# A change to a kernel

A Trainium2 kernel in Tile for eight cores. Each change is traced through the code before it is run; then its result is given, and at the end why.

## The inputs

From the reference program:

~~~python
D_MODEL = 1024
BATCH = 1
SEQ = 256
DEPTH = 2
EPS = 1e-6
D_FF = 4 * D_MODEL
CONV_CH = D_MODEL // 2
CONV_WIDTH = 31
ATTN_HEAD_DIM = 64
ATTN_HEADS = (D_MODEL // 2) // ATTN_HEAD_DIM
ATTN_WIDTH = ATTN_HEADS * ATTN_HEAD_DIM
MOBA_BLOCK = 256
MOBA_TOP_K = 3
MOBA_Q_CHUNK = 32
AB_IN_WIDTH = 2 * CONV_CH + 3 * ATTN_WIDTH
AB_OUT_WIDTH = CONV_CH + ATTN_WIDTH
LRU_WIDTH = D_MODEL
LRU_HEADS = 8
LRU_BLOCK = LRU_WIDTH // LRU_HEADS
LRU_CONV_WIDTH = 4
LRU_C = 8.0
N_EVEN = (DEPTH + 1) // 2
N_ODD = DEPTH // 2
kernel_name = "hybrid_conformer_moba_rglru_block"
_drawn_inputs = setup_float32
def setup_float32(seed: int = 0) -> dict:
    key = jax.random.key(0)
    ks = iter(jax.random.split(key, 32))
    f32 = jnp.float32
    def nrm(shape, fan_in):
        return jax.random.normal(next(ks), shape, f32) * (fan_in ** -0.5)
    def gain(shape):
        return 1.0 + 0.02 * jax.random.normal(next(ks), shape, f32)
    def bias(shape):
        return 0.01 * jax.random.normal(next(ks), shape, f32)
    x = jax.random.normal(next(ks), (BATCH, SEQ, D_MODEL), f32)
    a_c = jax.random.uniform(next(ks), (N_ODD, LRU_WIDTH), f32, 0.9, 0.999)
    a_base = a_c ** (1.0 / LRU_C)
    lam = jnp.log(a_base) - jnp.log1p(-a_base)
    return {
        "x": x,
        "mix_norm": gain((DEPTH, D_MODEL)),
        "mlp_norm": gain((DEPTH, D_MODEL)),
        "w_up": nrm((DEPTH, D_MODEL, D_FF), D_MODEL),
        "w_down": nrm((DEPTH, D_FF, D_MODEL), D_FF),
        "ab_w_in": nrm((N_EVEN, D_MODEL, AB_IN_WIDTH), D_MODEL),
        "ab_conv_w": nrm((N_EVEN, CONV_WIDTH, CONV_CH), CONV_WIDTH),
        "ab_ln_g": gain((N_EVEN, CONV_CH)),
        "ab_ln_b": bias((N_EVEN, CONV_CH)),
        "ab_w_out": nrm((N_EVEN, AB_OUT_WIDTH, D_MODEL), AB_OUT_WIDTH),
        "c_w_in": nrm((N_ODD, D_MODEL, 2 * LRU_WIDTH), D_MODEL),
        "c_conv_w": nrm((N_ODD, LRU_CONV_WIDTH, LRU_WIDTH), LRU_CONV_WIDTH),
        "c_conv_b": bias((N_ODD, LRU_WIDTH)),
        "c_w_r": nrm((N_ODD, LRU_HEADS, LRU_BLOCK, LRU_BLOCK), LRU_BLOCK),
        "c_b_r": bias((N_ODD, LRU_HEADS, LRU_BLOCK)),
        "c_w_i": nrm((N_ODD, LRU_HEADS, LRU_BLOCK, LRU_BLOCK), LRU_BLOCK),
        "c_b_i": bias((N_ODD, LRU_HEADS, LRU_BLOCK)),
        "c_lambda": lam,
        "c_w_out": nrm((N_ODD, LRU_WIDTH, D_MODEL), LRU_WIDTH),
        "final_norm": gain((D_MODEL,)),
    }
def setup_float32(seed=0):
    import zlib
    import numpy as np
    out = dict(_drawn_inputs(seed))
    spreads = {}
    factors = {'mix_norm': 2.85,
     'ab_ln_g': 14.1,
     'ab_ln_b': 27.884,
     'c_conv_b': 23.405,
     'c_b_r': 64.0,
     'c_b_i': 81.824,
     'final_norm': 23.476,
     'mlp_norm': 5.207}
    for name, (base, spread) in spreads.items():
        noise = np.random.default_rng([zlib.crc32(name.encode()), seed]).standard_normal(out[name].shape)
        drawn = base * np.exp(spread * noise) if base else spread * noise
        out[name] = __import__('jax').numpy.asarray(drawn.astype(out[name].dtype))
    for name, factor in factors.items():
        out[name] = (out[name] * factor).astype(out[name].dtype)
    return out
def setup_inputs():
    return {k: jnp.asarray(v).astype(jnp.bfloat16) for k, v in setup_float32(0).items()}
~~~

## The kernel

This version passes the check below. Lines that stand in the diff are not repeated here, as marked.

~~~python
from concourse import mybir
import concourse.bass as bass
from concourse.masks import make_identity
AF = mybir.ActivationFunctionType
OP = mybir.AluOpType
AX = mybir.AxisListType
BF = mybir.dt.bfloat16
F32 = mybir.dt.float32
MESH = ("core_a", "core_b", "hbm")
GROUPS = [list(range(8))]
EPS = 1e-6
LOG_SET = "natural_log_exp_and_others"
def input_shard_spec():
    return {
        "w_up": (None, None, MESH),
        "w_down": (None, MESH, None),
        "ab_conv_w": (None, None, MESH),
        "ab_w_out": (None, None, "hbm"),
        "c_w_out": (None, None, "hbm"),
        "c_conv_w": (None, None, MESH),
        "c_conv_b": (None, MESH),
        "c_w_r": (None, MESH, None, None),
        "c_b_r": (None, MESH, None),
        "c_w_i": (None, MESH, None, None),
        "c_b_i": (None, MESH, None),
        "c_lambda": (None, MESH),
    }
def kernel(tc, ins, outs):
    with tc.sbuf_pool(name="sb", bufs=1) as sb, tc.psum_pool(name="ps", bufs=1) as psp:
        with tc.manual_schedule():
            body(tc, ins, outs, sb, psp)
def body(tc, ins, outs, sb, psp):
    nc = tc.nc
    V, S, P, T = nc.vector, nc.scalar, nc.gpsimd, nc.tensor
    out = outs[0]
    def st(shape, dt, name):
        return sb.tile(shape, dt, name=name)
    def bank(shape, dt, b, name):
        return psp.tile(shape, dt, name=name, tag="bank%d" % b)
    xs = st([128, 2, 1024], BF, "xs")
    nc.sync.dma_start(out=xs[:, 0, :], in_=ins["x"][0, 0:128, :])
    nc.scalar.dma_start(out=xs[:, 1, :], in_=ins["x"][0, 128:256, :])
# ... lines 43 to 50 stand in the diff
    half = pid % 2
    pidv = nc.vector.partition_id()
    halfv = pidv % 2
    win = st([128, 8, 5, 64], BF, "win")
# ... lines 55 to 61 stand in the diff
    xo = st([64, 512], BF, "xo")
    nc.sync.dma_start(out=xo[:], in_=ins["x"][0, bass.ds((pid // 2) * 64, 64), bass.ds(half * 512, 512)])
    wo0 = st([128, 8, 512], BF, "wo0")
    for h in (1, 0):
        for q in range(2):
            nc.sync.dma_start(
                out=wo0[:, 4 * h + 2 * q : 4 * h + 2 * q + 2, :],
                in_=ins["ab_w_out"][0, 512 * h : 512 * h + 512, :].rearrange("(p b) c -> p b c", b=4)[:, 2 * q : 2 * q + 2, :],
            )
    prC = st([8, 128], BF, "prC")
    nc.sync.dma_start(out=prC[0:4, :], in_=ins["c_conv_w"][0])
    for r, nm in ((4, "c_conv_b"), (7, "c_lambda")):
        nc.sync.dma_start(out=prC[r : r + 1, :], in_=ins[nm][:, :])
    for r, nm in ((5, "c_b_r"), (6, "c_b_i")):
        nc.sync.dma_start(out=prC[r : r + 1, :], in_=ins[nm][:, 0, :])
    wup = [st([128, 8, 512], BF, "wup%d" % i) for i in range(2)]
    wdn = [st([128, 4, 1024], BF, "wdn%d" % i) for i in range(2)]
    cwi = st([128, 8, 2, 128], BF, "cwi")
    wri = st([128, 2, 128], BF, "wri")
    wo1 = st([128, 8, 512], BF, "wo1")
    gf = st([128, 256], BF, "gf")
    gate_n = [0]
    def gate(t):
        P.memset(t, 0.0)
    def load_up(i, k0):
        nc.sync.dma_start(out=wup[i][:, k0 : k0 + 2, :], in_=ins["w_up"][i, 128 * k0 : 128 * k0 + 256, :].rearrange("(k p) c -> p k c", p=128))
    def load_dn(i, f):
        nc.sync.dma_start(out=wdn[i][:, f, :], in_=ins["w_down"][i, 128 * f : 128 * f + 128, :])
    def load_cwi():
        csrc = ins["c_w_in"][0].rearrange("(k p) (g c) -> p k g c", p=128, g=2)
        for g in (1, 0):
            for q in range(2):
                nc.sync.dma_start(out=cwi[:, 4 * q : 4 * q + 4, g, :], in_=csrc[:, 4 * q : 4 * q + 4, g, bass.ds(pid * 128, 128)])
        nc.sync.dma_start(out=wri[:, 0, :], in_=ins["c_w_r"][0, 0])
        nc.sync.dma_start(out=wri[:, 1, :], in_=ins["c_w_i"][0, 0])
    def load_wo1():
        for q in range(4):
            nc.sync.dma_start(out=wo1[:, 2 * q : 2 * q + 2, :], in_=ins["c_w_out"][0, 256 * q : 256 * q + 256, :].rearrange("(r p) c -> p r c", p=128))
    def load_gf():
        for q in range(4):
            nc.sync.dma_start(
                out=gf[32 * q : 32 * q + 32, :],
                in_=ins["final_norm"][256 * q : 256 * q + 256].partition_broadcast(32),
            )
    zc = st([64, 4, 2, 64], BF, "zc")
    ya = st([64, 4, 2, 64], BF, "ya")
# ... lines 108 to 114 stand in the diff
    cx = st([128, 4, 8, 2, 32], BF, "cx")
    r2 = st([128, 32], F32, "r2")
    rb2 = st([128, 8, 32], F32, "rb2")
# ... lines 118 to 124 stand in the diff
        cx_sems = cc.sems[len(shared) - 1 :]
        def send(dst, src, pat, kind="rearrange", **kw):
            send_to(dst[:], sem_of[id(dst)], src, pat, kind, **kw)
        def send_to(dst, s, src, pat, kind="rearrange", **kw):
            inc = cc.remote_dma_broadcast_einops(dst, src, remote_sem=s, **{kind: pat}, **kw)
            cc.wait_inc(s, inc, acquire=[dst])
        idb = st([128, 128], BF, "idb")
        make_identity(nc, idb[:])
        onesb = st([128, 128], BF, "onesb")
        V.memset(onesb[:], 1.0)
        wrm = st([128, 512], BF, "wrm")
        V.memset(wrm[:], 0.0)
        nwarm = [0]
        def warm(n, cols=256):
            nwarm[0] += 1
            pwm = bank([128, 512], F32, 7, "pwm%d" % nwarm[0])
            for _ in range(n):
                T.matmul(pwm[:, 0:cols], onesb[:], wrm[:, 0:cols], start=True, stop=True)
        epst = st([128, 1], F32, "epst")
        V.memset(epst[:], EPS)
        nhalf = st([128, 2], F32, "nhalf")
        V.memset(nhalf[:], -0.5)
        quart = st([128, 1], F32, "quart")
        V.memset(quart[:], 0.25)
        stab = st([128, 8], F32, "stab")
        for h in range(8):
            V.memset(stab[:, h : h + 1], 2.0 ** -(h + 1))
        slope = st([128, 1], F32, "slope")
        V.tensor_copy(slope[:], stab[:, bass.ds(pidv, 1)])
        idf = st([128, 128], F32, "idf")
        V.tensor_copy(idf[:], idb[:])
        id2 = st([128, 64], F32, "id2")
        V.tensor_scalar(id2[0:64, :], idf[0:64, 0:64], 0.5, None, op0=OP.mult)
        V.tensor_scalar(id2[64:128, :], idf[64:128, 64:128], 0.5, None, op0=OP.mult)
        dist = st([128, 384], F32, "dist")
        P.iota(dist[:, 0:128], [[1, 128]], base=0, channel_multiplier=-1, allow_small_or_imprecise_dtypes=True)
        P.iota(dist[:, 128:384], [[1, 256]], base=-128, channel_multiplier=-1, allow_small_or_imprecise_dtypes=True)
        bias0 = st([128, 384], BF, "bias0")
        V.tensor_scalar(bias0[:], dist[:], slope[:], None, op0=OP.mult)
        bias = st([128, 384], BF, "bias")
        P.affine_select(bias[:, 0:128], bias0[:, 0:128], [[-1, 128]], OP.is_ge, -1e30, base=0, channel_multiplier=1)
        P.affine_select(bias[:, 128:384], bias0[:, 128:384], [[-1, 256]], OP.is_ge, -1e30, base=128, channel_multiplier=1)
        onesf = st([128, 128], F32, "onesf")
        P.memset(onesf[:], 1.0)
        onel = st([128, 128], BF, "onel")
        P.memset(onel[:], 1.0 / 512)
        z2 = st([128, 288], BF, "z2")
# ... lines 172 to 226 stand in the diff
            T.matmul(pvg[:], win[:, k, 0:2, :], xt[:, k, :], start=(n == 0), stop=(n == 7))
        prb = bank([128, 256], F32, 6, "prb")
        for i in range(2):
            T.matmul(prb[:, 128 * i : 128 * i + 128], onesf[:], dg[:, i, :], start=True, stop=True)
        rbx = st([128, 256], F32, "rbx")
        S.copy(rbx[:], prb[:])
        pqk = bank([128, 256], F32, 4, "pqk")
        for k in range(8):
            T.matmul(pqk[:], win[:, k, 2:4, :], xt[:, k, :], start=(k == 0), stop=(k == 7))
        psc = bank([128, 384], F32, 5, "psc")
        gt = st([64, 256], F32, "gt")
        V.tensor_tensor(gt[:], pvg[64:128, :], rbx[64:128, :], op=OP.mult)
        S.activation(gt[:], gt[:], AF.Tanh, scale=0.5)
        vt = st([64, 256], F32, "vt")
        V.tensor_tensor(vt[:], pvg[0:64, :], rbx[0:64, :], op=OP.mult)
        qT = st([64, 256], BF, "qT")
        kT = st([64, 256], BF, "kT")
        for h in range(2):
            hs_ = slice(128 * h, 128 * h + 128)
            V.scalar_tensor_tensor(z2[0:64, 30 + 128 * h : 158 + 128 * h], gt[:, hs_], 1.0, vt[:, hs_], op0=OP.add, op1=OP.mult)
            V.scalar_tensor_tensor(z2[64:128, 29 + 128 * h : 157 + 128 * h], gt[:, hs_], 1.0, vt[:, hs_], op0=OP.add, op1=OP.mult)
        V.scalar_tensor_tensor(qT[:], pqk[0:64, :], 0.125, rbx[0:64, :], op0=OP.mult, op1=OP.mult)
        V.tensor_tensor(kT[:], pqk[64:128, :], rbx[64:128, :], op=OP.mult)
        T.matmul(psc[:, 0:128], idb[:], bias[:, 0:128], start=True, stop=False, skip_group_check=True)
        T.matmul(psc[:, 128:384], idb[:], bias[:, 128:384], start=False, stop=False, skip_group_check=True)
        pv = bank([128, 2, 64], F32, 2, "pv")
        for i in range(2):
            for k in range(8):
                T.matmul(pv[:, i, :], xt[:, k, 128 * i : 128 * i + 128], win[:, k, 4, :], start=(k == 0), stop=(k == 7))
        vb = st([128, 2, 64], BF, "vb")
# ... lines 257 to 262 stand in the diff
            a = src[:].rearrange("p (s t) -> p s t", s=2).unsqueeze(2).broadcast_to([64, 2, 2, 64])
            if eng is S:
                S.copy(d, a)
            else:
                V.tensor_copy(d, a)
        for h in range(2):
            for j in range(16):
                T.matmul(pcv[h][:], dd[:, j, :], z2[:, 128 * h + 2 * j : 128 * h + 2 * j + 128], start=(j == 0), stop=(j == 15))
            dup_half(zc, pcv[h], h, (V, S)[h])
        T.matmul(psc[:, 128:384], qT[:, 128:256], kT[:], start=False, stop=True, skip_group_check=True)
# ... lines 273 to 279 stand in the diff
        rs = st([128, 2], F32, "rs")
        pe = st([128, 384], BF, "pe")
        sl = (slice(0, 128), slice(128, 384))
        for i in (1, 0):
            V.tensor_reduce(nmx[:, i : i + 1], psc[:, sl[i]], axis=AX.X, op=OP.max, negate=True)
            S.activation(pe[:, sl[i]], psc[:, sl[i]], AF.Exp, bias=nmx[:, i : i + 1], accum_out=sm[:, i : i + 1])
        warm(6)
        zsq = st([128, 4, 64], BF, "zsq")
        V.tensor_tensor(zsq[:], zcr[:], zcr[:], op=OP.mult)
        pst = bank([128, 2, 64], F32, 2, "pst")
        pst2 = bank([128, 64], F32, 6, "pst2")
        for b in range(4):
            T.matmul(pst[:, 0, :], onel[:], zcr[:, b, :], start=(b == 0), stop=(b == 3))
        for b in range(4):
# ... lines 294 to 300 stand in the diff
        rstd = st([128, 64], F32, "rstd")
        def bc_b(ap):
            return ap.unsqueeze(1).broadcast_to([128, 4, 64])
        def probs(i):
            V.tensor_scalar(pe[:, sl[i]], pe[:, sl[i]], rs[:, i : i + 1], None, op0=OP.mult)
# ... lines 306 to 311 stand in the diff
        V.tensor_tensor(var[:], pst2[:], var[:], op=OP.subtract)
        V.reciprocal(rs[:, 0:1], sm[:, 0:1])
        V.tensor_scalar(var[:], var[:], 0.0, None, op0=OP.max)
        probs(0)
# ... lines 316 to 386 stand in the diff
            for n in range(4):
                for f in range(4):
                    mm(f, n)
            x1 = own_x1(i)
            sq = st([128, 8, 32], BF, "sq1_%d" % i)
            P.tensor_tensor(sq[:], x1, x1, op=OP.mult)
            for f in range(4):
                for n in range(4, 8):
                    mm(f, n)
                rl = st([128, 256], F32, "rl%d_%d" % (i, f))
                S.activation(rl[:], pz[f][:], AF.Relu)
# ... lines 398 to 406 stand in the diff
                    pd[m] = bank([128, 256], F32, (0, 5, 7, 1, 3, 4, 6, 0)[m], "pd%d_%d" % (i, m))
                T.matmul(pd[m][:], wdn[i][:, f, 128 * m : 128 * m + 128], hid[f][:], start=(f == 0), stop=(f == 3))
            def evac(m):
                src = pd[m][:].rearrange("p (s t) -> p s t", s=8)
                dst = dn[i][m // 2][:, :, m % 2, :]
                if m % 2 == 0:
                    S.copy(dst, src)
                else:
                    V.tensor_copy(dst, src)
                    send(dr[i][m // 2], dn[i][m // 2][:], "R p S m t -> S p R m t")
            for f in range(4):
                for m in range(4):
                    mm(m, f)
# ... lines 420 to 425 stand in the diff
            V.tensor_tensor(xm[:], x1, bc_m(vv[:], 8), op=OP.mult)
            for m in range(4, 8):
                for f in range(4):
                    mm(m, f)
# ... lines 430 to 460 stand in the diff
        hid, x1, sq = up(0)
        lam = prCT[:, 7:8]
# ... lines 463 to 481 stand in the diff
            prCT[:, 0:4].unsqueeze(2).broadcast_to([128, 4, 128]),
            op=OP.mult,
        )
        sq2 = st([128, 8, 32], BF, "sq2")
        pxr = bank([128, 256], F32, 4, "pxr")
        pg = bank([128, 256], F32, 6, "pg")
        pm2 = bank([128, 32], F32, 0, "pm2")
        def cmm(p):
            for g, ps in ((1, pxr), (0, pg)):
                for k in (2 * p, 2 * p + 1):
                    T.matmul(ps[:], cwi[:, k, g, :], cx[:, p, :, k % 2, :], start=(k == 0), stop=(k == 7))
# ... lines 493 to 510 stand in the diff
        S.activation(r2[:], r2[:], AF.Exp, scale=-0.5)
        S.preload_act_table_set("exp_and_others")
        send(rb2, r2[:], "R p t -> S p R t", "repeat")
        gate(wo1[0:1, 0, 0:1])
        load_wo1()
        for k0 in (0, 4, 2, 6):
            load_up(1, k0)
        load_gf()
        cmm(1)
        cmm(2)
# ... lines 521 to 562 stand in the diff
            V.tensor_copy(
                res1[:, 2 * a : 2 * a + 2, :].rearrange("p m (r t) -> p m r t", r=2),
                cx[:, bass.ds(halfv * 2 + a, 1), bass.ds((pidv // 2) * 2, 2), :, :].rearrange("p o r m t -> p (o m) r t"),
            )
        for k in (0, 4, 2, 6):
            scale_up(1, k, V)
        for k in (1, 5, 3, 7):
            scale_up(1, k, S)
        warm(24)
        out_proj(1, wo1, lambda kt: ycr[:, kt, :], (range(8),), res1)
        gate(wdn[1][0:1, 0, 0:1])
        for f in range(4):
            load_dn(1, f)
        warm(8)
        hid, x3, sq3 = up(1)
        rq, xm = down(1, hid, x3, sq3, lambda m: None)
        pft = bank([128, 256], BF, 4, "pft")
        pms = bank([128, 1], F32, 6, "pms")
        sq4 = st([128, 8, 4, 32], BF, "sq4")
        x4 = st([128, 8, 32], BF, "x4")
        def fin_t(p):
            for mi in range(2):
                T.transpose(pft[32 * p : 32 * p + 32, 128 * mi : 128 * mi + 128], x4[:, 2 * p + mi, :], idb[:])
# ... lines 586 to 614 stand in the diff
~~~

## The check

Each version is built for the chip and then run in the instruction-level simulator with its race detector on. The run must end, and the outputs must be finite and agree with the reference within bounds. A version can fail by a data race, a semaphore race, a deadlock, NaN or inf, wrong values, a read of memory that it has not written, or a refusal by the build. The simulator fills memory that was never written with NaN and refuses most reads of bytes that still belong to an earlier tile. Tile gives a tile its slot at its first write; tiles of one tag take their slots in the order in which the code first writes them, while other ready work may be reordered; a deadlock over slots is found when the kernel is built.

## Change 1, to the kernel above

~~~diff
--- before.py
+++ after.py
@@ -43,8 +43,9 @@
     S.preload_act_table_set("exp_and_others")
     prA = st([16, 128], BF, "prA")
     nc.scalar.dma_start(out=prA[:], in_=ins["mix_norm"][:, :].rearrange("a (k p) -> (a k) p", p=128))
-    prB = st([32, 128], BF, "prB")
+    prB = st([16, 128], BF, "prB")
     V.memset(prB[:], 0.0)
+    prM = st([16, 128], BF, "prM")
     nc.scalar.dma_start(out=prB[0:15, :], in_=ins["ab_conv_w"][0, 0:30, :].rearrange("(j two) c -> j (two c)", two=2))
     nc.scalar.dma_start(out=prB[15:16, 0:64], in_=ins["ab_conv_w"][0, 30:31, :])
     pid = nc.sync.partition_id()
@@ -55,7 +56,7 @@
     wsrc = ins["ab_w_in"][0].rearrange("(k p) (g c) -> p k g c", p=128, g=5)
     for g in (1, 0, 2, 3, 4):
         nc.sync.dma_start(out=win[:, :, g, :], in_=wsrc[:, :, g, bass.ds(pid * 64, 64)])
-    nc.sync.dma_start(out=prB[16:32, :], in_=ins["mlp_norm"][:, :].rearrange("a (k p) -> (a k) p", p=128))
+    nc.sync.dma_start(out=prM[:], in_=ins["mlp_norm"][:, :].rearrange("a (k p) -> (a k) p", p=128))
     lnp = st([128, 2, 4], BF, "lnp")
     nc.sync.dma_start(out=lnp[:, 0, :], in_=ins["ab_ln_g"][0].rearrange("(p b) -> p b", b=4))
     nc.sync.dma_start(out=lnp[:, 1, :], in_=ins["ab_ln_b"][0].rearrange("(p b) -> p b", b=4))
@@ -108,7 +109,7 @@
     zcr = st([128, 4, 64], BF, "zcr")
     yar = st([128, 4, 64], BF, "yar")
     xg = [st([128, 4, 64], BF, "xg%d" % i) for i in range(2)]
-    hx = [[st([128, 8, 2, 64], BF, "hx%d_%d" % (i, p)) for p in range(2)] for i in range(2)]
+    hx = [[st([128, 8, 64], BF, "hx%d_%d" % (i, p)) for p in range(4)] for i in range(2)]
     dn = [[st([128, 8, 2, 32], BF, "dn%d_%d" % (i, p)) for p in range(4)] for i in range(2)]
     dr = [[st([128, 8, 2, 32], BF, "dr%d_%d" % (i, p)) for p in range(4)] for i in range(2)]
     x2b = st([128, 8, 32], BF, "x2b")
@@ -118,7 +119,7 @@
     yc = st([128, 4, 2, 64], BF, "yc")
     ycr = st([128, 8, 64], BF, "ycr")
     fo = st([128, 256], BF, "fo")
-    fr = [st([64, 8, 256], BF, "fr%d" % h) for h in range(2)]
+    fr = [st([32, 8, 256], BF, "fr%d" % q) for q in range(4)]
     shared = [zcr, yar, *hx[0], *hx[1], *dr[0], *dr[1], rb2, ycr, *fr, cx]
     with tc.collective(replica_groups=GROUPS, shared_outs=[t[:] for t in shared], sems=len(shared) + 3) as cc:
         sem_of = {id(t): s for t, s in zip(shared, cc.sems)}
@@ -172,55 +173,66 @@
         P.memset(z2[:], 0.0)
         xp = st([128, 260], BF, "xp")
         P.memset(xp[:], 0.0)
-        ssq = st([128, 2], F32, "ssq")
+        ssq = st([128, 3], F32, "ssq")
         junk0 = st([128, 1024], BF, "junk0")
         junk1 = st([128, 1024], BF, "junk1")
+        S.activation(junk0[:], xs[:, 0, :], AF.Square, scale=1.0 / 32, accum_out=ssq[:, 0:1])
+        S.activation(junk0[:, 0:512], xs[:, 1, 0:512], AF.Square, scale=1.0 / 32, accum_out=ssq[:, 1:2])
         V.scalar_tensor_tensor(
-            junk1[:], xs[:, 1, :], 1.0 / 1024, xs[:, 1, :], op0=OP.mult, op1=OP.mult, accum_out=ssq[:, 1:2]
+            junk1[:, 0:512], xs[:, 1, 512:1024], 1.0 / 1024, xs[:, 1, 512:1024], op0=OP.mult, op1=OP.mult, accum_out=ssq[:, 2:3]
         )
-        S.activation(junk0[:], xs[:, 0, :], AF.Square, scale=1.0 / 32, accum_out=ssq[:, 0:1])
+        rx = st([128, 2], F32, "rx")
+        sse = st([128, 2], F32, "sse")
+        P.tensor_tensor(sse[:, 0:1], ssq[:, 0:1], epst[:], op=OP.add)
+        P.tensor_tensor(rx[:, 0:1], sse[:, 0:1], nhalf[:, 0:1], op=OP.pow)
+        V.scalar_tensor_tensor(sse[:, 1:2], ssq[:, 1:2], EPS, ssq[:, 2:3], op0=OP.add, op1=OP.add)
+        P.tensor_tensor(rx[:, 1:2], sse[:, 1:2], nhalf[:, 0:1], op=OP.pow)
         pxb = [bank([128, 3, 256], BF, b, "px%d" % b) for b in (0, 1, 5)]
         def px(k):
             return pxb[k // 3][:, k % 3, :]
         warm(5)
         prAT = st([128, 16], F32, "prAT")
         ppa = bank([128, 16], BF, 2, "ppa")
-        prBT = st([128, 32], F32, "prBT")
-        ppb = bank([128, 32], BF, 6, "ppb")
-        for i in (1, 0):
+        prBT = st([128, 16], F32, "prBT")
+        ppb = bank([128, 16], BF, 4, "ppb")
+        for i in range(2):
             for k in range(8):
                 T.transpose(px(k)[:, 128 * i : 128 * i + 128], xs[:, i, 128 * k : 128 * k + 128], idb[:])
-            if i == 1:
+            if i == 0:
                 T.transpose(ppa[:], prA[:], idb[0:16, 0:16])
-                warm(1)
+        T.transpose(ppb[:], prB[:], idb[0:16, 0:16])
         V.tensor_copy(prAT[:], ppa[:])
+        V.tensor_copy(prBT[:], ppb[:])
+        warm(4)
         def gmix(a, k):
             return prAT[:, 8 * a + k : 8 * a + k + 1]
         xt = st([128, 8, 256], BF, "xt")
+        dg = st([128, 2, 128], F32, "dg")
         dve_k = (0, 1, 2, 6, 7)
         for k in range(8):
             if k in dve_k:
                 V.tensor_scalar(xt[:, k, :], px(k), gmix(0, k), None, op0=OP.mult)
             else:
                 S.activation(xt[:, k, :], px(k), AF.Copy, scale=gmix(0, k))
-            if k == 1:
-                V.tensor_scalar(ssq[:], ssq[:], EPS, None, op0=OP.add)
-                rx = st([128, 2], F32, "rx")
-                P.tensor_tensor(rx[:], ssq[:], nhalf[:], op=OP.pow)
-        T.transpose(ppb[:], prB[:], idb[0:32, 0:32])
-        V.tensor_copy(prBT[:], ppb[:])
-        dg = st([128, 2, 128], F32, "dg")
-        for i in range(2):
-            V.tensor_scalar(dg[:, i, :], idf[:], rx[:, i : i + 1], None, op0=OP.mult)
+            if k in (1, 2):
+                V.tensor_scalar(dg[:, k - 1, :], idf[:], rx[:, k - 1 : k], None, op0=OP.mult)
         dd = st([128, 16, 64], BF, "dd")
         P.tensor_tensor(
             dd[:],
             id2[:].unsqueeze(1).broadcast_to([128, 16, 64]),
-            prBT[:, 0:16].unsqueeze(2).broadcast_to([128, 16, 64]),
+            prBT[:].unsqueeze(2).broadcast_to([128, 16, 64]),
             op=OP.mult,
         )
         def gmlp(a, k):
-            return prBT[:, 16 + 8 * a + k : 16 + 8 * a + k + 1]
+            return prMT[:, 8 * a + k : 8 * a + k + 1]
+        prMT = st([128, 16], F32, "prMT")
+        def scale_w(w, k, g, eng):
+            if eng is S:
+                S.activation(w, w, AF.Copy, scale=g)
+            else:
+                eng.tensor_scalar(w, w, g, None, op0=OP.mult)
+        def scale_up(i, k, eng):
+            scale_w(wup[i][:, k, :], k, gmlp(i, k), eng)
         korder = (0, 3, 1, 4, 2, 5, 6, 7)
         pvg = bank([128, 256], F32, 3, "pvg")
         for n, k in enumerate(korder):
@@ -257,6 +269,16 @@
         for i in range(2):
             S.activation(vb[:, i, :], pv[:, i, :], AF.Copy, scale=rx[:, i : i + 1])
         S.preload_act_table_set(LOG_SET)
+        pxo = bank([128, 4, 64], BF, 1, "pxo")
+        for k in range(4):
+            T.transpose(pxo[:, k, :], xo[:, 128 * k : 128 * k + 128], idb[0:64, 0:64])
+        ppm = bank([128, 16], BF, 3, "ppm")
+        T.transpose(ppm[:], prM[:], idb[0:16, 0:16])
+        xres = st([128, 4, 64], F32, "xres")
+        S.copy(xres[:], pxo[:])
+        S.copy(prMT[:], ppm[:])
+        lnf = st([128, 2, 4], F32, "lnf")
+        S.copy(lnf[:], lnp[:])
         pcv = [bank([64, 128], F32, b, "pcv%d" % b) for b in (6, 0)]
         def dup_half(dst, src, h, eng):
             d = dst[:, 2 * h : 2 * h + 2, :, :]
@@ -273,7 +295,7 @@
         T.matmul(psc[:, 0:128], qT[:, 0:128], kT[:, 0:128], start=False, stop=True, skip_group_check=True)
         send(zcr, zc[:].rearrange("p s d t -> p (s d) t"), "R (a b) S t -> S (R a) b t", sizes={"b": 4})
         gate(wup[0][0:1, 0, 0:1])
-        for k0 in (0, 4):
+        for k0 in (0, 4, 2, 6):
             load_up(0, k0)
         nmx = st([128, 2], F32, "nmx")
         sm = st([128, 2], F32, "sm")
@@ -294,7 +316,6 @@
             T.matmul(pst2[:], onel[:], zsq[:, b, :], start=(b == 0), stop=(b == 3))
         mu = st([128, 64], F32, "mu")
         var = st([128, 64], F32, "var")
-        lnf = st([128, 2, 4], F32, "lnf")
         ppt = bank([128, 3, 128], BF, 1, "ppt")
         pt = st([128, 3, 128], BF, "pt")
         zd = st([128, 4, 64], F32, "zd")
@@ -306,6 +327,8 @@
             for j in ((1, 2), (0,))[1 - i]:
                 T.transpose(ppt[:, j, :], pe[:, 128 * j : 128 * j + 128], idb[:])
         V.tensor_copy(mu[:], pst[:, 0, :])
+        P.tensor_tensor(zd[:], zcr[:], bc_b(mu[:]), op=OP.subtract)
+        P.tensor_tensor(zd[:], zd[:], lnf[:, 0, :].unsqueeze(2).broadcast_to([128, 4, 64]), op=OP.mult)
         V.reciprocal(rs[:, 1:2], sm[:, 1:2])
         V.tensor_tensor(var[:], mu[:], mu[:], op=OP.mult)
         probs(1)
@@ -316,71 +339,54 @@
         S.activation(rstd[:], var[:], AF.Ln, bias=epst[:])
         S.activation(rstd[:], rstd[:], AF.Exp, scale=-0.5)
         S.preload_act_table_set("silu_and_others")
-        V.tensor_copy(lnf[:], lnp[:])
         V.tensor_copy(pt[:], ppt[:])
-        V.tensor_tensor(zd[:], zcr[:], bc_b(mu[:]), op=OP.subtract)
+        warm(4)
         po = [bank([64, 128], F32, b, "po%d" % b) for b in (3, 4)]
         T.matmul(po[1][:], vb[:, 0, :], pt[:, 1, :], start=True, stop=False)
         T.matmul(po[1][:], vb[:, 1, :], pt[:, 2, :], start=False, stop=True)
         T.matmul(po[0][:], vb[:, 0, :], pt[:, 0, :], start=True, stop=True)
-        V.tensor_tensor(zd[:], zd[:], lnf[:, 0, :].unsqueeze(2).broadcast_to([128, 4, 64]), op=OP.mult)
-        dup_half(ya, po[1], 1, V)
-        dup_half(ya, po[0], 0, V)
+        dup_half(ya, po[1], 1, S)
+        dup_half(ya, po[0], 0, S)
         send(yar, ya[:].rearrange("p s d t -> p (s d) t"), "R (a b) S t -> S (R a) b t", sizes={"b": 4})
-        gate(wup[0][0:1, 2, 0:1])
-        for k0 in (2, 6):
-            load_up(0, k0)
-        load_dn(0, 0)
+        gate(wdn[0][0:1, 0, 0:1])
+        for f in (0, 1):
+            load_dn(0, f)
         V.tensor_tensor(zd[:], zd[:], bc_b(rstd[:]), op=OP.mult)
         V.tensor_tensor(zd[:], zd[:], lnf[:, 1, :].unsqueeze(2).broadcast_to([128, 4, 64]), op=OP.add)
         ycv = st([128, 4, 64], BF, "ycv")
         S.activation(ycv[:], zd[:], AF.Silu)
-        pxo = bank([128, 4, 64], BF, 6, "pxo")
-        for k in range(4):
-            T.transpose(pxo[:, k, :], xo[:, 128 * k : 128 * k + 128], idb[0:64, 0:64])
-        xres = st([128, 4, 64], F32, "xres")
-        V.tensor_copy(xres[:], pxo[:])
-        warm(10)
-        def scale_w(w, k, g, eng):
-            if eng is S:
-                S.activation(w, w, AF.Copy, scale=g)
-            else:
-                eng.tensor_scalar(w, w, g, None, op0=OP.mult)
-        def scale_up(i, k, eng):
-            scale_w(wup[i][:, k, :], k, gmlp(i, k), eng)
+        for k in (0, 4):
+            scale_up(0, k, V)
+        warm(6)
         def out_proj(i, w, rhs_of, groups, res, before=None):
-            pw = [bank([128, 2, 64], F32, (0, 5)[p], "pw%d_%d" % (i, p)) for p in range(2)]
+            pw = [bank([128, 64], F32, (0, 5, 2, 7)[m], "pw%d_%d" % (i, m)) for m in range(4)]
             for gi, grp in enumerate(groups):
                 if gi and before:
                     before()
-                for p in range(2):
+                for m in range(4):
                     for n, kt in enumerate(grp):
-                        for mi in range(2):
-                            m = 2 * p + mi
-                            first = gi == 0 and n == 0 and mi == 0
-                            last = gi == len(groups) - 1 and n == len(grp) - 1
-                            T.matmul(
-                                pw[p][:, mi, :], w[:, kt, 128 * m : 128 * m + 128], rhs_of(kt),
-                                start=first, stop=last, skip_group_check=True,
-                            )
+                        T.matmul(
+                            pw[m][:], w[:, kt, 128 * m : 128 * m + 128], rhs_of(kt),
+                            start=(gi == 0 and n == 0), stop=(gi == len(groups) - 1 and n == len(grp) - 1),
+                        )
                     if gi == len(groups) - 1:
-                        V.tensor_tensor(xg[i][:, 2 * p : 2 * p + 2, :], pw[p][:], res[:, 2 * p : 2 * p + 2, :], op=OP.add)
-                        send(hx[i][p], xg[i][:, 2 * p : 2 * p + 2, :], "R p m t -> S p R m t", "repeat")
+                        V.tensor_tensor(xg[i][:, m, :], pw[m][:], res[:, m, :], op=OP.add)
+                        send(hx[i][m], xg[i][:, m, :], "R p t -> S p R t", "repeat")
         def own_x1(i):
-            x1 = st([128, 2, 2, 2, 32], F32, "x1_%d" % i)
-            for p in range(2):
-                V.tensor_copy(x1[:, :, p, :, :], hx[i][p][:, bass.ds((pidv // 2) * 2, 2), :, bass.ds(halfv * 32, 32)])
-            return x1[:].rearrange("p a b c t -> p (a b c) t")
+            x1 = st([128, 2, 4, 32], F32, "x1_%d" % i)
+            for m in range(4):
+                V.tensor_copy(x1[:, :, m, :], hx[i][m][:, bass.ds((pidv // 2) * 2, 2), bass.ds(halfv * 32, 32)])
+            return x1[:].rearrange("p a m t -> p (a m) t")
         def up(i):
             pz = [bank([128, 256], F32, (1, 3, 4, 6)[f], "pz%d_%d" % (i, f)) for f in range(4)]
             hid = [st([128, 256], BF, "hid%d_%d" % (i, f)) for f in range(4)]
-            ks = [(0, 0, 0), (1, 0, 0), (4, 1, 0), (5, 1, 0), (2, 0, 1), (3, 0, 1), (6, 1, 1), (7, 1, 1)]
+            ks = [(0, 0), (4, 1), (1, 0), (5, 1), (2, 0), (6, 1), (3, 0), (7, 1)]
             def mm(f, n):
-                k, c, p = ks[n]
+                k, c = ks[n]
                 T.matmul(
                     pz[f][:],
                     wup[i][:, k, 128 * f : 128 * f + 128],
-                    hx[i][p][:, c::2, k % 2, :],
+                    hx[i][k % 4][:, c::2, :],
                     start=(n == 0),
                     stop=(n == 7),
                 )
@@ -398,9 +404,6 @@
                 V.scalar_tensor_tensor(hid[f][:], pz[f][:], 0.0, rl[:], op0=OP.max, op1=OP.mult)
             return hid, x1, sq
         def down(i, hid, x1, sq, extra):
-            pm = bank([128, 32], F32, 2, "pm%d" % i)
-            for k in range(8):
-                T.matmul(pm[:], onesb[:], sq[:, k, :], start=(k == 0), stop=(k == 7))
             pd = {}
             def mm(m, f):
                 if f == 0:
@@ -420,6 +423,9 @@
             vv = st([128, 32], F32, "vv%d" % i)
             rq = st([128, 32], F32, "rq%d" % i)
             xm = st([128, 8, 32], F32, "xm%d" % i)
+            pm = bank([128, 32], F32, 2, "pm%d" % i)
+            for k in range(8):
+                T.matmul(pm[:], onesb[:], sq[:, k, :], start=(k == 0), stop=(k == 7))
             for m in range(4):
                 evac(m)
             V.tensor_scalar(vv[:], pm[:], 1.0 / 1024, EPS, op0=OP.mult, op1=OP.add)
@@ -430,31 +436,32 @@
                 evac(m)
                 if m == 5:
                     V.reciprocal(rq[:], vv[:])
-                extra(m)
+                if m < 7:
+                    extra(m)
             return rq, xm
-        def reduce_start(i, p, xm):
+        def reduce_piece(i, p, xm):
             psu = bank([128, 2, 32], F32, (2, 5, 1, 3)[p], "psu%d_%d" % (i, p))
-            T.matmul(psu[:], idf[:], xm[:, 2 * p : 2 * p + 2, :], start=True, stop=False)
+            if p == 3:
+                T.matmul(psu[:], idf[:], xm[:, 2 * p : 2 * p + 2, :], start=True, stop=False)
+            for r in range(8):
+                T.matmul(psu[:], idb[:], dr[i][p][:, r, :, :], start=(p < 3 and r == 0), stop=(p == 3 and r == 7))
+            if p < 3:
+                T.matmul(psu[:], idf[:], xm[:, 2 * p : 2 * p + 2, :], start=False, stop=True)
             return psu
-        def reduce_piece(i, p, psu):
-            for r in range(8):
-                T.matmul(psu[:], idb[:], dr[i][p][:, r, :, :], start=False, stop=(r == 7))
         def bc_m(ap, n):
             return ap.unsqueeze(1).broadcast_to([128, n, 32])
         def rhs0(kt):
             return ycv[:, kt, :] if kt < 4 else yar[:, kt - 4, :]
         out_proj(0, wo0, rhs0, ((4, 5, 6, 7), (0, 1, 2, 3)), xres, lambda: warm(6))
-        gate(wdn[0][0:1, 1, 0:1])
-        for f in (1, 2, 3):
+        gate(wdn[0][0:1, 2, 0:1])
+        for f in (2, 3):
             load_dn(0, f)
         load_cwi()
-        for k in (0, 4, 2, 6):
-            scale_up(0, k, V)
-        for k in (1, 5, 3, 7):
-            scale_up(0, k, S if k in (1, 3) else V)
+        for k in (1, 5, 2, 6, 3, 7):
+            scale_up(0, k, S if k in (5, 3) else V)
         S.preload_act_table_set(LOG_SET)
         prCT = st([128, 8], F32, "prCT")
-        ppc = bank([128, 8], BF, 2, "ppc")
+        ppc = bank([128, 8], BF, 1, "ppc")
         T.transpose(ppc[:], prC[:], idb[0:8, 0:8])
         V.tensor_copy(prCT[:], ppc[:])
         warm(8)
@@ -463,19 +470,18 @@
         ch = st([128, 4], F32, "ch")
         bh = st([128, 2], F32, "bh")
         dc = st([128, 4, 128], BF, "dc")
+        V.tensor_scalar(ch[:, 0:1], lam, -1.0, 0.0, op0=OP.mult, op1=OP.max)
+        V.scalar_tensor_tensor(ch[:, 1:2], lam, -1.0, lam, op0=OP.mult, op1=OP.min)
+        V.tensor_scalar(bh[:], prCT[:, 5:7], 0.5, None, op0=OP.mult)
+        S.activation(ch[:, 2:3], ch[:, 1:2], AF.Exp)
+        S.activation(ch[:, 2:3], ch[:, 2:3], AF.Ln, bias=1.0)
         def extra0(m):
-            for k in (2 * m - 8, 2 * m - 7):
-                scale_w(cwi[:, k, :, :], k, gmix(1, k), (S, V)[k % 2])
-            if m == 6:
-                V.tensor_scalar(ch[:, 0:1], lam, -1.0, 0.0, op0=OP.mult, op1=OP.max)
-                V.scalar_tensor_tensor(ch[:, 1:2], lam, -1.0, lam, op0=OP.mult, op1=OP.min)
-                V.tensor_scalar(bh[:], prCT[:, 5:7], 0.5, None, op0=OP.mult)
-                S.activation(ch[:, 2:3], ch[:, 1:2], AF.Exp)
-                S.activation(ch[:, 2:3], ch[:, 2:3], AF.Ln, bias=1.0)
-            if m == 7:
-                V.tensor_tensor(ch[:, 2:3], ch[:, 2:3], ch[:, 0:1], op=OP.add)
-                V.tensor_scalar(ch[:, 3:4], ch[:, 2:3], -4.0, None, op0=OP.mult)
+            ks = ((0, 1, 2), (3, 4, 5), (6, 7))[m - 4]
+            for k in ks:
+                scale_w(cwi[:, k, :, :], k, gmix(1, k), S if k in (1, 4) else V)
         rq, xm = down(0, hid, x1, sq, extra0)
+        V.tensor_tensor(ch[:, 2:3], ch[:, 2:3], ch[:, 0:1], op=OP.add)
+        V.tensor_scalar(ch[:, 3:4], ch[:, 2:3], -4.0, None, op0=OP.mult)
         P.tensor_tensor(
             dc[:],
             idf[:].unsqueeze(1).broadcast_to([128, 4, 128]),
@@ -493,18 +499,17 @@
         def smm(p):
             for k in (2 * p, 2 * p + 1):
                 T.matmul(pm2[:], onesb[:], sq2[:, k, :], start=(k == 0), stop=(k == 7))
-        psus = [reduce_start(0, p, xm) for p in range(4)]
-        warm(2)
         for p in range(4):
-            reduce_piece(0, p, psus[p])
-            if p:
-                smm(p - 1)
+            psu = reduce_piece(0, p, xm)
+            if p >= 2:
+                smm(p - 2)
             if p < 3:
                 warm(1)
             ms = slice(2 * p, 2 * p + 2)
-            V.tensor_tensor(x2b[:, ms, :], psus[p][:], bc_m(rq[:], 2), op=OP.mult)
+            V.tensor_tensor(x2b[:, ms, :], psu[:], bc_m(rq[:], 2), op=OP.mult)
             send_to(cx[:, p], cx_sems[p], x2b[:, ms, :], "R p m t -> S p R m t", "repeat")
             S.activation(sq2[:, ms, :], x2b[:, ms, :], AF.Square, scale=1.0 / 32)
+        smm(2)
         cmm(0)
         smm(3)
         S.activation(r2[:], pm2[:], AF.Ln, bias=epst[:])
@@ -521,42 +526,55 @@
         cmm(3)
         warm(3)
         rbf = rb2[:].rearrange("p r t -> p (r t)")
-        V.tensor_tensor(xp[:, 3:259], pxr[:], rbf, op=OP.mult)
-        pc4 = bank([128, 256], F32, 2, "pc4")
-        for j in range(4):
-            T.matmul(pc4[:], dc[:, j, :], xp[:, j : j + 256], start=(j == 0), stop=(j == 3))
         gh = st([128, 256], F32, "gh")
-        V.scalar_tensor_tensor(gh[:], pg[:], 0.5, rbf, op0=OP.mult, op1=OP.mult)
         xc = st([128, 256], BF, "xc")
-        V.tensor_scalar(xc[:], pc4[:], prCT[:, 4:5], None, op0=OP.add)
-        pri = [bank([128, 256], F32, b, "pri%d" % b) for b in (5, 1)]
-        for j in range(2):
-            T.matmul(pri[j][:], wri[:, j, :], xc[:], start=True, stop=True)
         gs = st([128, 256], F32, "gs")
-        P.tensor_tensor(gs[:], gh[:], gh[:], op=OP.mult)
-        C0 = 2.0 * 0.7978845608028654
-        P.tensor_scalar(gs[:], gs[:], C0 * 4 * 0.044715, C0, op0=OP.mult, op1=OP.add)
-        P.tensor_tensor(gs[:], gs[:], gh[:], op=OP.mult)
         sg = st([128, 2, 256], F32, "sg")
         aa = st([128, 256], F32, "aa")
         a2 = st([128, 256], F32, "a2")
         mt = st([128, 256], F32, "mt")
         ix = st([128, 256], F32, "ix")
         gg = st([128, 256], BF, "gg")
-        hs = st([128, 256], BF, "hs")
-        S.activation(sg[:, 0, :], pri[0][:], AF.Tanh, scale=0.5, bias=bh[:, 0:1])
-        S.activation(aa[:], sg[:, 0, :], AF.Exp, scale=ch[:, 3:4], bias=ch[:, 3:4])
-        S.activation(sg[:, 1, :], pri[1][:], AF.Tanh, scale=0.5, bias=bh[:, 1:2])
-        S.activation(gs[:], gs[:], AF.Tanh)
+        hs = [st([128, 128], (F32, BF)[h], "hs%d" % h) for h in range(2)]
+        pc4 = [bank([128, 128], F32, b, "pc4_%d" % b) for b in (2, 0)]
+        pri = [bank([128, 2, 128], F32, b, "pri%d" % b) for b in (5, 1)]
+        C0 = 2.0 * 0.7978845608028654
+        C1 = C0 * 4 * 0.044715
+        H = (slice(0, 128), slice(128, 256))
+        for h in range(2):
+            V.tensor_tensor(xp[:, 3 + 128 * h : 131 + 128 * h], pxr[:, H[h]], rbf[:, H[h]], op=OP.mult)
+            for j in range(4):
+                T.matmul(pc4[h][:], dc[:, j, :], xp[:, j + 128 * h : j + 128 * h + 128], start=(j == 0), stop=(j == 3))
+        V.scalar_tensor_tensor(gh[:], pg[:], 0.5, rbf, op0=OP.mult, op1=OP.mult)
+        P.tensor_tensor(gs[:], gh[:], gh[:], op=OP.mult)
+        for h in range(2):
+            V.tensor_scalar(xc[:, H[h]], pc4[h][:], prCT[:, 4:5], None, op0=OP.add)
+            for j in range(2):
+                T.matmul(pri[h][:, j, :], wri[:, j, :], xc[:, H[h]], start=True, stop=True)
+        warm(24)
+        for h in range(2):
+            S.activation(sg[:, 0, H[h]], pri[h][:, 0, :], AF.Tanh, scale=0.5, bias=bh[:, 0:1])
+            S.activation(sg[:, 1, H[h]], pri[h][:, 1, :], AF.Tanh, scale=0.5, bias=bh[:, 1:2])
+            S.activation(aa[:, H[h]], sg[:, 0, H[h]], AF.Exp, scale=ch[:, 3:4], bias=ch[:, 3:4])
+            if h == 0:
+                V.scalar_tensor_tensor(gs[:], gs[:], C0 / C1, gh[:], op0=OP.add, op1=OP.mult)
+            V.scalar_tensor_tensor(ix[:, H[h]], sg[:, 1, H[h]], 1.0, xc[:, H[h]], op0=OP.add, op1=OP.mult)
+            V.tensor_tensor(a2[:, H[h]], aa[:, H[h]], aa[:, H[h]], op=OP.mult)
+            if h == 0:
+                S.activation(gs[:], gs[:], AF.Tanh, scale=C1)
         S.preload_act_table_set("sqrt_and_others")
-        V.tensor_tensor(a2[:], aa[:], aa[:], op=OP.mult)
-        V.scalar_tensor_tensor(ix[:], sg[:, 1, :], 1.0, xc[:], op0=OP.add, op1=OP.mult)
-        S.activation(mt[:], a2[:], AF.Sqrt, scale=-0.25, bias=quart[:])
         V.scalar_tensor_tensor(gg[:], gs[:], 1.0, gh[:], op0=OP.add, op1=OP.mult)
-        V.tensor_tensor(ix[:], ix[:], mt[:], op=OP.mult)
-        V.tensor_tensor_scan(hs[:], aa[:], ix[:], 0.0, op0=OP.mult, op1=OP.add)
-        dup = lambda t: t[:].rearrange("p (s t) -> p s t", s=4).unsqueeze(2).broadcast_to([128, 4, 2, 64])
-        V.tensor_tensor(yc[:], dup(hs), dup(gg), op=OP.mult)
+        for h in range(2):
+            S.activation(mt[:, H[h]], a2[:, H[h]], AF.Sqrt, scale=-0.25, bias=quart[:])
+        dup = lambda t: t.rearrange("p (s t) -> p s t", s=2).unsqueeze(2).broadcast_to([128, 2, 2, 64])
+        for h in range(2):
+            V.tensor_tensor(ix[:, H[h]], ix[:, H[h]], mt[:, H[h]], op=OP.mult)
+        for h in range(2):
+            V.tensor_tensor_scan(
+                hs[h][:], aa[:, H[h]], ix[:, H[h]], 0.0 if h == 0 else hs[0][:, 127:128], op0=OP.mult, op1=OP.add
+            )
+        for h in range(2):
+            V.tensor_tensor(yc[:, 2 * h : 2 * h + 2, :, :], dup(hs[h][:]), dup(gg[:, H[h]]), op=OP.mult)
         send(ycr, yc[:].rearrange("p s d t -> p (s d) t"), "R p S t -> S p R t")
         res1 = st([128, 4, 64], F32, "res1")
         for a in range(2):
@@ -586,29 +604,25 @@
         def fin_s(p):
             for m in (2 * p, 2 * p + 1):
                 T.matmul(pms[:], sq4[:, m, :, :], onesb[:, 0:1], start=(m == 0), stop=(m == 7))
-        psus = [reduce_start(1, p, xm) for p in range(4)]
-        warm(2)
         for p in range(4):
-            reduce_piece(1, p, psus[p])
-            if p:
-                fin_t(p - 1)
-                fin_s(p - 1)
+            psu = reduce_piece(1, p, xm)
+            if p >= 2:
+                fin_t(p - 2)
+                fin_s(p - 2)
             ms = slice(2 * p, 2 * p + 2)
-            V.tensor_tensor(x4[:, ms, :], psus[p][:], bc_m(rq[:], 2), op=OP.mult)
+            V.tensor_tensor(x4[:, ms, :], psu[:], bc_m(rq[:], 2), op=OP.mult)
             S.activation(sq4[:, ms, :, :], x4[:, ms, :].unsqueeze(2).broadcast_to([128, 2, 4, 32]), AF.Square, scale=1.0 / 32)
-        fin_t(3)
-        fin_s(3)
+        for p in (2, 3):
+            fin_t(p)
+            fin_s(p)
         rf = st([128, 1], F32, "rf")
         S.activation(rf[:], pms[:], AF.Sqrt, bias=epst[:])
         V.reciprocal(rf[:], rf[:])
         V.scalar_tensor_tensor(fo[:], pft[:], rf[:], gf[:], op0=OP.mult, op1=OP.mult)
-        for h in range(2):
-            send(fr[h], fo[64 * h : 64 * h + 64, :], "R p c -> S p R c", "repeat")
-        for h in range(2):
-            for q in range(2):
-                eng = (nc.sync, nc.scalar)[q]
-                c0 = 512 * h + 256 * q
-                eng.dma_start(
-                    out=out[0, :, c0 : c0 + 256].rearrange("(r t) c -> t r c", t=32),
-                    in_=fr[h][32 * q : 32 * q + 32, :, :],
-                )
+        for q in range(4):
+            send(fr[q], fo[32 * q : 32 * q + 32, :], "R p c -> S p R c", "repeat")
+        for q in range(4):
+            (nc.sync, nc.scalar)[q % 2].dma_start(
+                out=out[0, :, 256 * q : 256 * q + 256].rearrange("(r t) c -> t r c", t=32),
+                in_=fr[q][:],
+            )
~~~

### Trace

1. Hunks in order.
 - `prB` [32,128] becomes `prB` and `prM`, both [16,128]; the `mlp_norm` DMA moves to `prM`.
 - `hx` becomes four tiles [128,8,64] per layer; `fr` becomes four [32,8,256]; `shared` grows with them.
 - Start: `ssq` gets three columns, new `sse`, `rx` moves up, `ppb` goes to bank 4, `dg` is built inside the loop, and `prMT` and the scale helpers move.
 - `pxo` (bank 1), `ppm` (bank 3), `xres` and `lnf` move before the convolution; four `load_up(0, k0)` are issued at once.
 - `zd` steps move to P; `dup_half(ya, ...)` moves to S.
 - `out_proj`: `pw` becomes four tiles in banks (0, 5, 2, 7).
 - `own_x1` and `up` take new indices; in `down`, `pm` is later; `reduce_piece` absorbs `reduce_start`; `ppc` goes to bank 1; `extra0` is regrouped.
 - LRU is split in halves: `pc4` banks 2 and 0, `pri` banks 5 and 1, `hs` a pair.
 - Tail: `fin_t`/`fin_s` lag by two, four sends, four output DMAs.

2. Does `prB` still cover what its transpose reads? The memset fills 16 rows; DMAs fill rows 0 to 14 and half of row 15. `T.transpose(ppb[:], prB[:], idb[0:16, 0:16])` reads exactly those 16. `prM` is filled whole by a [16,128] source. `gmlp` reads `prMT[:, 8*a+k]`, columns 0 to 15. Closed.

3. Is `rx` the same number? For i=0: `ssq[:, 0:1]` plus `epst`, then pow -0.5. For i=1: S squares columns 0 to 511 with (1/32)², V takes 512 to 1023 with 1/1024, and `sse[:, 1:2]` = S sum + EPS + V sum. All columns are written before being read under their own names. P touches SBUF only, as the Trainium skill requires of GpSimd. `dg` for k=1 and 2 covers both halves before `prb` reads them.

4. Are the early PSUM tiles orderly? Bank 4: `ppb`, copied to `prBT`, then `pqk`, then `po4`. Bank 1: `px1`, last read by the `xt` loop, then `pxo`, read by `S.copy(xres[:], pxo[:])`, then `ppt`. Bank 3: `pvg`, read by the `gt` and `vt` lines, then `ppm`, read by `S.copy(prMT[:], ppm[:])`, then `po3`. Each earlier tile has its last access ahead of the next tile's first write. Closed.

5. Do the `hx` indices agree? `out_proj` sends piece m as [128,64] per source R. In `up`, `ks` pairs k=0..3 with c=0 and k=4..7 with c=1, and reads `hx[i][k % 4][:, c::2, :]`, shape [128,4,64], 256 columns. Trip n=0: k=0, tile 0, even R. Middle n=3: k=5, tile 1, odd R. Last n=7: k=7, tile 3, odd R. Each k equals 4c+m. `own_x1` lays out (a, m, t) with the same 4a+m. Closed.

6. Who holds bank 7 during `out_proj(0, ...)`? The helper is
 `pw = [bank([128, 64], F32, (0, 5, 2, 7)[m], ...) for m in range(4)]`
 and `warm` is
 `pwm = bank([128, 512], F32, 7, "pwm%d" % nwarm[0])`.
 Both carry tag `bank7` in a pool with `bufs=1`, so one slot exists. The call passes `((4, 5, 6, 7), (0, 1, 2, 3))` and `lambda: warm(6)`.
 Trip gi=0: `before` is skipped. m=0 writes `pw[0]`, bank 0; m=1 bank 5; m=2 bank 2; m=3 writes `pw[3]`, four matmuls kt=4..7, the first with start=True, none with stop=True. `pw[3]` now owns the bank 7 slot. gi is not the last, so nothing reads it.
 Trip gi=1: `if gi and before: before()` runs first. `warm(6)` makes a new `pwm` tile and issues `T.matmul(pwm[:, 0:cols], ...)` on the tensor queue. Its first write needs the bank 7 slot.

7. Can that slot be free by then? `pw[3]` is released after its last access, which is `V.tensor_tensor(xg[i][:, m, :], pw[m][:], ...)` for m=3 in trip gi=1. That add needs the matmuls kt=0..3 into `pw[3]`, the last with stop=True. Those stand after `warm(6)` on the same tensor queue. So the `pwm` matmul waits for the add, the add for the gi=1 matmuls, and those stand behind the `pwm` matmul.

8. Could the gi=1 matmuls overtake the warm ones? The body is inside `with tc.manual_schedule():`, which by its name keeps the written order per engine; the Trainium skill's tensor-engine page has matmuls start and complete in program order, so the hardware opens no way round. Only a builder that moved ready matmuls ahead of a slot wait would escape. Before the change `pw` used only banks 0 and 5, so the `warm(6)` between groups met no open tile in bank 7. The cycle is new.

9. Does the layer 1 call meet it too? `out_proj(1, ..., (range(8),), res1)` has one group and no `before`, so bank 7 is taken and finished in one trip; the `warm(24)` tile before it has no reader and frees at its last matmul. Closed there.

10. Remaining places. `down`: bank 2 passes from `pw0_2` to `pm0` after the `xg` add. `reduce_piece`: for p<3 the start is at r=0 and the stop at the `idf` matmul; for p=3 the reverse; each has one start and one stop. `extra0` covers k=0..7 over m=4, 5, 6. `pri[h][:, 0, :]` and `[:, 1, :]` both start in one bank, but each is a single matmul, so cleared bits lose no data. The scan's second half starts from `hs[0][:, 127:128]`, F32, written by the first. `gs` becomes (gh² + C0/C1)·gh, scaled by C1 in Tanh: the same argument. `fr[q]` matches columns 256q of `out`, as `gf` does.

11. Weighing: one fault stands, the slot cycle on tag `bank7` between `pw0_3` and the `pwm` tile of the in-between `warm(6)`. It depends on no timing, only on the written order, and it would be met while the kernel is built, before any value is computed. The forecast is a deadlock, with a small chance left that the builder reorders around the wait.

Verdict before the run: it deadlocks (chance of passing: 5 in 100).

### Result

The version deadlocked.

~~~text
concourse.bass_interp.DeadlockException: Deadlock detected!
Tile pwm6_525 (needed by I-526, InstMatmult from kernel.py::143) is waiting for a slot of tag 'bank7' of pool 'ps' (bufs=1); all of that tag's slots are held by pw0_3_508.
If the tiles on a line above must be live at the same time, raise bufs= for their tag or give some of them another tag.
Core 0, ins I-527, InstMatmult from kernel.py::143 deadlocked waiting for instruction I-526, InstMatmult from kernel.py::143 to start in instruction I-527
Core 0, ins I-528, InstMatmult from kernel.py::143 deadlocked waiting for instruction I-527, InstMatmult from kernel.py::143 to start in instruction I-528
Core 0, ins I-532, InstMatmult from kernel.py::368 deadlocked waiting for instruction I-531, InstMatmult from kernel.py::143 to start in instruction I-532
Core 0, ins I-533, InstMatmult from kernel.py::368 deadlocked waiting for instruction I-532, InstMatmult from kernel.py::368 to start in instruction I-533
Core 0, ins I-534, InstMatmult from kernel.py::368 deadlocked waiting for instruction I-533, InstMatmult from kernel.py::368 to start in instruction I-534
Core 0, ins I-536, InstTensorTensor from kernel.py::373 deadlocked waiting for instruction I-535, InstMatmult from kernels/tile_
~~~

## Trying a fix

Steps 6 to 8 found this fault. Tag bank7 has one slot, held by `pw0_3_508`; I-526 at line 143 is `warm`'s first matmul into `pwm6_525`. The repair moves piece 3 to bank 6, whose earlier tile `pst2` is read by the `var` line beforehand.

~~~diff
--- before.py
+++ after.py
@@ -360,5 +360,5 @@
         warm(6)
         def out_proj(i, w, rhs_of, groups, res, before=None):
-            pw = [bank([128, 64], F32, (0, 5, 2, 7)[m], "pw%d_%d" % (i, m)) for m in range(4)]
+            pw = [bank([128, 64], F32, (0, 5, 2, 6)[m], "pw%d_%d" % (i, m)) for m in range(4)]
             for gi, grp in enumerate(groups):
                 if gi and before:
~~~

With `pw0_3` in bank 6, `warm(6)` meets no open tile in bank 7. In layer 0 bank 6 passes from `pst2` to `pw0_3` to `pz0_3`; in layer 1 from `pg`, read by the `gh` line, to `pw1_3` to `pz1_3`. Each handover waits only for an earlier reader. The one-bank patch adds no tile or space. The risk is a second fault in the large change, such as in the halved LRU or the split sends, that the build stop hid. Chance of passing: 88 in 100.

The patched version passed the check.

The pass confirms that bank 7 was the only fault the check met. The patch cures it, adds no tile and keeps four output pieces. It gives up one thing: the first `pz` matmul of bank 6 now also waits for piece 3's add in each layer. By the printed lines bank 1 would also serve, since the `pt` copy reads `ppt` beforehand in layer 0 and the Tanh lines read `pri[1]` beforehand in layer 1; it was not run. No hunk was tested alone, and the patched version was not run on a chip.

## Why change 1 failed

The rule is that of a tag with `bufs=1`: it has one slot, which is freed only after its tile's last access. The reader of an open `out_proj` piece stands under `if gi == len(groups) - 1`, so a filler between the groups may not ask for that piece's tag. Before the change `pw` used `(0, 5)[p]`, clear of the filler's bank 7.

On a chip. The build stops while the instructions are being ordered, so no program exists and nothing reaches a chip.

The trace in hindsight. Two details of step 1 are false, and neither bears on the deadlock: it says that `prMT` and `ppm` move, but the diff adds both as new tiles. Steps 6 and 7 decided it.

Step 8 rested partly on a guess, that `tc.manual_schedule()` keeps the written order per engine; the message settles it for these instructions, since I-532 waits for I-531 to start. Step 11's remaining doubt, a builder reordering around the wait, is settled the same way. The patched version, which differs in one line, ran the places closed in steps 2 to 5 and 10 and met the check. Step 9 was not put to the test: the patched version keeps `pw` out of bank 7 in the layer 1 call as well.

To carry over. When an accumulator that stays open across a filler step is moved to another PSUM tag with `bufs=1`, check which tag the filler uses: if it is the same and, under `tc.manual_schedule()`, the accumulator's reader waits for matmuls that stand behind the filler on the tensor queue, the slot can never be freed.
